# Stack of attention, convolution and gated feed-forward layers over 256 tokens

A Trainium2 kernel in raw Bass, and a series of changes to it. Each change is traced through the code, then its result is given.

Each phase (norm, mix, ffn, add or post) is written once per engine, and counting semaphores order the engines. Weights stream as numbered units: the sync queue loads unit n into one of three `raw` slots, the scalar engine makes the high part in one of six `w_hi` slots, the vector engine subtracts to make `w_lo`, and the tensor engine multiplies in three passes and increments `unit_used`. In `ffn`, gate and up results alternate between banks 4, 5 and banks 6, 7; the scalar engine applies `Silu`, the vector engine forms the product `f_p`, and its two parts `f_hi` and `f_lo` feed the down projection, which accumulates in banks 0 to 3. In the mixers, queries and keys are kept channel-major, scores go through `s_buf` to an `Exp` with row sums, and the transposed weights multiply the values. The loop waits add a multiple of the turn to a static count, two per turn for chunks, six per turn for units, and 32 per turn on `raw_in`, where each load adds 16.

## The inputs

The reference program's inputs, by name, type and shape:

~~~text
x: float32 [1, 256, 1024]
norm1_g: float32 [1, 1024]
w_in: float32 [1, 1024, 2560]
glu_b: float32 [1, 1024]
q_norm_g: float32 [1, 64]
k_norm_g: float32 [1, 64]
dw_w: float32 [1, 31, 512]
dw_b: float32 [1, 512]
conv_ln_g: float32 [1, 512]
conv_ln_b: float32 [1, 512]
w_out: float32 [1, 1024, 1024]
norm2_g: float32 [1, 1024]
w_gate: float32 [1, 1024, 2816]
w_up: float32 [1, 1024, 2816]
w_down: float32 [1, 2816, 1024]
norm_g_2: float32 [2, 6, 1024]
ffn_wg_2: float32 [2, 2, 1024, 2816]
ffn_wu_2: float32 [2, 2, 1024, 2816]
ffn_wd_2: float32 [2, 2, 2816, 1024]
even_w_in_2: float32 [1, 1024, 3368]
even_w_out_2: float32 [1, 1024, 1024]
even_lambda_2: float32 [1, 4, 64]
even_subln_2: float32 [1, 128]
odd_w_in_2: float32 [1, 1024, 3072]
odd_w_out_2: float32 [1, 1024, 1024]
odd_rel_bias_2: float32 [1, 16, 320]
~~~

## The kernel

This version passes the check below. Parts that the changes do not touch are left out, as marked.

~~~python
import math
from contextlib import ExitStack
import numpy as np
import concourse.bass as bass
from concourse import mybir
F32 = mybir.dt.float32
F32R = mybir.dt.float32r
ALU = mybir.AluOpType
ACT = mybir.ActivationFunctionType
AX = mybir.AxisListType
P = 128
S = 256
T = S // P
D = 1024
KT = D // P
FF = 2816
UC = 256
UNIT = KT * UC
CHUNKS = FF // UC
HW = 512
RAWS = 3
SLOTS = 6
LEAD = SLOTS - 1
TAPS = 31
EPS = 1e-6
NEG = -1e30
TAKEN = -3e38
TOPK = 64
LAMBDA_INIT = 0.8 - 0.6 * math.exp(-0.3 * 0)
WS = 9984
def host_tables():
    def rope(dim):
        inv = (np.float32(10000.0) ** (-np.arange(0, dim, 2, dtype=np.float32) / np.float32(dim))).astype(np.float32)
        ang = np.arange(S, dtype=np.float32)[:, None] * inv[None, :]
        c, s = np.cos(ang).astype(np.float32), np.sin(ang).astype(np.float32)
        return np.concatenate([c, c, -s, s], axis=1)
# ... lines 37 to 46 left out
def build(nc, a, out, phases):
    stack = ExitStack()
    with stack:
        def sb(name, shape, dt=F32):
            return stack.enter_context(nc.sbuf_tensor(name, shape, dt))
        def sem(name):
            return stack.enter_context(nc.semaphore(name))
# ... lines 54 to 74 left out
        bank = [stack.enter_context(nc.psum_tensor(f"bank{i}", [P, 512], F32)) for i in range(8)]
        def wv(at, *shape):
            n = int(np.prod(shape))
            v = ws[:, at:at + n]
            if len(shape) == 1:
                return v
            names = "abcd"[:len(shape)]
            return v.rearrange(f"p ({' '.join(names)}) -> p {' '.join(names)}",
                               **{c: s for c, s in zip(names, shape)})
        xn = wv(0, T, D)
        junk = wv(2048, D)
        f_s = wv(3072, 2, 512)
        f_p = wv(4096, 2, 512)
        p_rows, w_rows = wv(5120, P), wv(5248, P)
        lam_in, qk_g = wv(5376, 256), wv(5632, 2, 64)
        t1, t2, qr, qsq = wv(0, 512), wv(512, 512), wv(1024, 2, T, UC), wv(2048, 512)
        s_buf, p_buf, pt_buf = wv(0, 2, 384), wv(768, 2, 384), wv(1536, 2, 384)
        def heads64(buf, h):
            return buf[64 * (h % 2):64 * (h % 2) + 64, h // 2, :]
        def attention_plan(heads, q, k, v, o, mask, h0, bias=False):
            return dict(heads=heads, q=q, k=k, v=v, o=o, mask=mask, h0=h0, bias=bias, scale=1.0 if bias else 0.125,
                        mx=st[:, 48:48 + 2 * heads], nmax=st[:, 80:80 + 2 * heads], sum=st[:, 112:112 + 2 * heads])
        def table_mask(base):
            return lambda h, t: base[:, 0:128] if t == 0 else base[:, 128:384]
        h0 = 0
        for ph in phases:
            if ph["kind"] != "mix":
                continue
            if ph["which"] == "first":
                q, k, v = wv(5752, 4, S), wv(6776, 4, S), wv(7800, T, HW)
                V = dict(sig=wv(2560, 4, S), o=wv(2560, T, HW), hpad=wv(3584, 4, S + TAPS - 1), sq=wv(3584, 4, S),
                         acc=wv(4728, 4, S), cen=wv(0, 4, S), var=wv(1024, S), sw=wv(5752, 4, S), z=wv(6776, 4, S), v=v)
                V["L"] = attention_plan(8, lambda h, q=q: heads64(q, h), lambda h, k=k: heads64(k, h),
                                        lambda h, kt, v=v: v[:, kt, 64 * h:64 * h + 64],
                                        lambda h, t: bank[t][:, 64 * h:64 * h + 64], table_mask(masks[:, 0:384]), h0)
                h0 += 8
                w = a["w_in"][0]
                ph["units"] = ([(w, 3 * HW + HW + UC * i, UC, ("glu_g", i)) for i in range(2)]
                               + [(w, 3 * HW + UC * i, UC, ("glu_a", i)) for i in range(2)]
                               + [(w, HW + UC * i, UC, ("rope", 64, k[:, 2 * i:2 * i + 2, :], 1)) for i in range(2)]
                               + [(w, UC * i, UC, ("rope", 64, q[:, 2 * i:2 * i + 2, :], 0)) for i in range(2)]
                               + [(w, 2 * HW + UC * i, UC, ("v", v[:, :, UC * i:UC * (i + 1)])) for i in range(2)])
                ph["w_out"] = a["w_out"][0]
            elif ph["which"] == "even":
# ... lines 119 to 122 left out
                V = dict(iq=iq, ik=ik, rel=wv(768, 2, 384), sc=wv(0, 384), sel=sel, iw=wv(9856, T, 8),
# ... lines 124 to 134 left out
                two = lambda c0, dst: [(w, c0 + UC * i, UC, ("rope", 64, dst[:, 2 * i:2 * i + 2, :], None)) for i in range(2)]
                val = lambda c0, dst: [(w, c0 + UC * i, UC, ("v", dst[:, :, UC * i:UC * (i + 1)])) for i in range(2)]
                ph["units"] = ([(w, 6 * HW, UC, ("rope", 32, iq, None)), (w, 6 * HW + UC, 40, ("tail", 32, ik, None))]
                               + two(at, bq) + two(at + HW, bk) + two(0, aq) + two(HW, ak) + val(2 * HW, av) + val(at + 2 * HW, bv))
                ph["w_out"] = a["even_w_out_2"][0]
            else:
                q, k, v = wv(2304, 8, S), wv(4352, 8, S), wv(6400, T, D)
                bias = wv(8448, 3, 384)
                V = dict(bias=bias, o=wv(2304, T, D))
                def reversed_bias(h, t):
                    b = bias[:, h % 3, 0:128] if t == 0 else bias[:, h % 3, 128:384]
                    n = b.shape[1]
                    return bass.AP(b.tensor, b.offset + n - 1, [list(b.ap[0]), [-1, n]])
                V["L"] = attention_plan(16, lambda h: heads64(q, h), lambda h: heads64(k, h),
                                        lambda h, kt: v[:, kt, 64 * h:64 * h + 64],
                                        lambda h, t: bank[2 * t + h // 8][:, 64 * (h % 8):64 * (h % 8) + 64], reversed_bias, h0, bias=True)
                h0 += 16
                w = a["odd_w_in_2"][0]
                ph["units"] = ([(w, UC * i, UC, ("c", q[:, 2 * i:2 * i + 2, :], 0.125)) for i in range(4)]
                               + [(w, D + UC * i, UC, ("c", k[:, 2 * i:2 * i + 2, :])) for i in range(4)]
                               + [(w, 2 * D + UC * i, UC, ("v", v[:, :, UC * i:UC * (i + 1)])) for i in range(4)])
                ph["w_out"] = a["odd_w_out_2"][0]
            ph["views"] = V
        raw_in = [sem(f"raw_in{i}") for i in range(RAWS)]
        setup_in = [sem(f"setup_in{i}") for i in range(3)]
        x_in = sem("x_in")
        hi_done = sem("hi_done")
        lo_done = sem("lo_done")
        unit_used = sem("unit_used")
        consts_set = sem("consts_set")
        params_T = sem("params_T")
        params_ok = sem("params_ok")
        x_ready = sem("x_ready")
        sq_done = sem("sq_done")
# ... lines 169 to 214 left out
        for ph in phases:
# ... lines 216 to 220 left out
            elif ph["kind"] == "mix":
                ph["left"] = []
                for j, u in enumerate(ph["units"]):
                    widths[n_units + j] = u[2]
                    uses[j % 4] += 1
                    ph["left"].append(uses[j % 4])
                n_units += len(ph["units"]) + 4
            ph["after"] = n_units
        N_UNITS = n_units
        GLU_B, DW_B, LN_G, LN_B = 64, 72, 76, 80
        def col_src(w, c0, nc_=UC):
            return w.rearrange("(k p) n -> p k n", p=P)[:, :, bass.ds(c0, nc_)]
        def row_src(w, r0):
            return w[bass.ds(r0, UC), :].rearrange("(r p) n -> p r n", p=P)
        def raw_view(n, w, by_rows=False):
            v = raw[:, n % RAWS, 0:KT * w]
            return v.rearrange("p (r n) -> p r n", r=2) if by_rows else v.rearrange("p (k n) -> p k n", k=KT)
        block = stack.enter_context(nc.Block())
        @block.sync
        def _(sp):
            def load(n, src, width=UC, by_rows=False, turn=0):
                if n >= RAWS or not isinstance(turn, int):
                    sp.wait_ge(lo_done, n - RAWS + 1 + SLOTS * turn)
                sp.dma_start(raw_view(n, width, by_rows), src).then_inc(raw_in[n % RAWS], 16)
            for ph in phases:
                n = ph["n0"]
                if ph["kind"] == "mix":
                    for w, c0, width, _ in ph["units"]:
                        load(n, col_src(w, c0, width), width)
                        n += 1
                    for r in range(4):
                        load(n, row_src(ph["w_out"], r * UC), by_rows=True)
                        n += 1
                elif ph["kind"] == "ffn":
                    load(n, col_src(ph["wg"], 0))
                    load(n + 1, col_src(ph["wu"], 0))
                    with sp.Fori(0, CHUNKS // 2) as i:
                        for j in range(2):
                            m = n + 2 + 3 * j
                            c0 = i * (2 * UC) + (1 + j) * UC
                            load(m, col_src(ph["wg"], c0), turn=i)
                            load(m + 1, col_src(ph["wu"], c0), turn=i)
                            load(m + 2, row_src(ph["wd"], i * (2 * UC) + j * UC), by_rows=True, turn=i)
                    load(n + 3 * CHUNKS - 1, row_src(ph["wd"], FF - UC), by_rows=True)
            sp.wait_ge(out_done, 16)
        @block.scalar
        def _(act):
            seen = {}
            def nx(s, k=1):
                seen[id(s)] = seen.get(id(s), 0) + k
                return seen[id(s)]
            cur = [0]
            def split_hi(n, width=UC, turn=0):
                act.wait_ge(raw_in[n % RAWS], 16 * (n // RAWS + 1) + turn * (16 * SLOTS // RAWS))
                if n >= SLOTS or not isinstance(turn, int):
                    act.wait_ge(unit_used, n - SLOTS + 1 + turn * SLOTS)
                w = KT * width
                nc.scalar.activation(w_hi[:, n % SLOTS, 0:w], raw[:, n % RAWS, 0:w], ACT.Copy).then_inc(hi_done, 1)
            def split_to(n):
                while cur[0] < min(n, N_UNITS):
                    split_hi(cur[0], widths.get(cur[0], UC))
                    cur[0] += 1
            def norm(ph):
                act.wait_ge(x_ready, nx(x_ready))
                for t in range(T):
                    if t:
                        act.wait_ge(sq_done, seen[id(sq_done)])
                    nc.scalar.activation(junk, x_sb[:, t, :], ACT.Square, accum_out=st[:, t:t + 1]).then_inc(sq_done, 1)
                    nx(sq_done)
                for k in range(KT):
                    if k % 2 == 0:
                        act.wait_ge(x_T, nx(x_T))
                    g = ph["g"] * KT + k
                    nc.scalar.activation(t_hi[:, k, :], bank[4 + k // 2][:, (k % 2) * S:(k % 2 + 1) * S], ACT.Copy,
                                         scale=p_col[:, g:g + 1]).then_inc(t_hi_ok, 1)
            def post_squares(ph):
                act.wait_ge(unit_used, ph["after"])
                for i in range(2 * T):
                    if i:
                        act.wait_ge(sq_done, seen[id(sq_done)])
                    nc.scalar.activation(junk[:, 0:512], bank[i][:, :], ACT.Square, accum_out=st[:, 4 + i:5 + i]).then_inc(sq_done, 1)
                    nx(sq_done)
            def ffn(ph):
                n0 = ph["n0"]
                def chunk(s, c, turn=0):
                    act.wait_ge(unit_used, s + 1 + turn * SLOTS)
                    nc.scalar.activation(f_s[:, c % 2, :], bank[4 + 2 * (c % 2)][:, :], ACT.Silu).then_inc(silu_done, 1)
                    act.wait_ge(prod_done, CHUNKS * ph["f"] + c + 1 + turn * 2)
                    nc.scalar.activation(f_hi[:, c % 2, :], f_p[:, c % 2, :], ACT.Copy).then_inc(prodhi_done, 1)
                split_to(n0 + 5)
                chunk(n0, 0)
                whole = CHUNKS // 2 if ph["n0"] + 3 * CHUNKS < N_UNITS else CHUNKS // 2 - 1
                with act.Fori(0, whole) as i:
                    for j in range(2):
                        for u in range(3):
                            split_hi(n0 + 5 + 3 * j + u, turn=i)
                        chunk(n0 + 2 + 3 * j, 1 + j, turn=i)
                cur[0] = n0 + 5 + 6 * whole
                for c in range(1 + 2 * whole, CHUNKS):
                    split_to(n0 + 3 * c + 5)
                    chunk(n0 + 3 * c - 1, c)
            def keep_rope(role):
                r = nx(rope_T) - 1
                act.wait_ge(rope_T, r + 1)
                n = S if role[0] == "tail" else 2 * S
                src = bank[4 + r % 4][:, 0:n]
                if role[0] != "tail":
                    src = src.rearrange("p (a s) -> p a s", a=2)
                nc.scalar.activation(role[2], src, ACT.Copy).then_inc(rope_kept, 1)
            def keep_unit(ph, j):
                act.wait_ge(unit_used, ph["n0"] + j + 1)
                nc.scalar.activation(ph["units"][j][3][1], bank[j % 4][:, :].rearrange("p (a s) -> p a s", a=2), ACT.Copy,
                                     scale=(ph["units"][j][3] + (1.0,))[2])\
                    .then_inc(bank_free[j % 4], 1)
            def keep_pt(L, h):
                act.wait_ge(pt_done, L["h0"] + h + 1)
                if h >= 2:
                    act.wait_ge(o_done, L["h0"] + h - 1)
                nc.scalar.activation(pt_buf[:, h % 2, :], bank[6 + h % 2][:, 0:384], ACT.Copy).then_inc(pt_kept, 1)
            def attention(L):
                for h in range(L["heads"]):
                    act.wait_ge(nmax_ok, L["h0"] + h + 1)
                    if h >= 2:
                        act.wait_ge(pt_done, L["h0"] + h - 1)
                    for t, (lo, hi) in enumerate(((0, 128), (128, 384))):
                        c = 2 * h + t
                        nc.scalar.activation(p_buf[:, h % 2, lo:hi], s_buf[:, h % 2, lo:hi], ACT.Exp, scale=L["scale"],
                                             bias=L["nmax"][:, c:c + 1], accum_out=L["sum"][:, c:c + 1]).then_inc(p_done, 1)
                    if h >= 1:
                        keep_pt(L, h - 1)
                keep_pt(L, L["heads"] - 1)
            def out_hi(banks):
                for j, b in enumerate(banks):
                    act.wait_ge(o_T, nx(o_T))
                    nc.scalar.activation(t_hi[:, 2 * j:2 * j + 2, :], bank[b][:, :].rearrange("p (a s) -> p a s", a=2),
                                         ACT.Copy).then_inc(t_hi_ok, 1)
            def project(ph):
                roped_before = None
# ... lines 359 to 379 left out
            def mix_first(ph):
                V = ph["views"]
# ... lines 382 to 387 left out
                for ct in range(4):
                    nc.scalar.activation(V["sw"][:, ct, :], V["z"][:, ct, :], ACT.Silu, scale=p_col[:, LN_G + ct:LN_G + ct + 1],
                                         bias=p_col[:, LN_B + ct:LN_B + ct + 1]).then_inc(swish_ok, 1)
                act.wait_ge(swish_ok, 4)
                nc.scalar.activation(t_hi[:, 4:8, :], V["sw"], ACT.Copy).then_inc(t_hi_ok, 1)
                out_hi((6, 7))
            def mix_even(ph):
                V = ph["views"]
# ... lines 396 to 407 left out
            def mix_odd(ph):
                project(ph)
                attention(ph["views"]["L"])
                nx(o_ready)
                out_hi((4, 5, 6, 7))
            for t in range(T):
                act.dma_start(x_sb[:, t, :], a["x"][0, t * P:(t + 1) * P, :]).then_inc(x_in, 16)
            act.wait_ge(lam_sum, 1)
            nc.scalar.activation(st[:, 22:24], st[:, 20:22], ACT.Exp).then_inc(lam_exp, 1)
            act.wait_ge(params_T, 2)
            nc.scalar.activation(p_col[:, :], bank[0][:, 0:P], ACT.Copy).then_inc(params_ok, 1)
            nc.scalar.activation(tap_col[:, :], bank[1][:, 0:P], ACT.Copy).then_inc(params_ok, 1)
            act.wait_ge(params_ok, 2)
            for ph in phases:
# ... lines 422 to 432 left out
        def _(pool):
            seen = {}
            def nx(s, k=1):
                seen[id(s)] = seen.get(id(s), 0) + k
                return seen[id(s)]
            nc.gpsimd.memset(minus_half[:, :], -0.5).then_inc(consts_set, 1)
            nc.gpsimd.memset(mean_w[:, :], 1.0 / HW).then_inc(consts_set, 1)
            nc.gpsimd.memset(ws[:, 5120:5376], 0.0).then_inc(consts_set, 1)
            pool.wait_ge(consts_set, 3)
            pool.dma_start(ident[:, :], a["ident_tab"]).then_inc(setup_in[0], 16)
            for src, r0, nr in a["param_rows"]:
                pool.dma_start(p_rows[r0:r0 + nr, :], src).then_inc(setup_in[0], 16)
            pool.dma_start(w_rows[0:4 * TAPS, :], a["dw_w"][0].rearrange("t (c p) -> (t c) p", p=P)).then_inc(setup_in[0], 16)
            pool.dma_start(rope[:, :, :], a["rope_tab"].rearrange("(t p) c -> p t c", p=P)).then_inc(setup_in[1], 16)
            for i, name in enumerate(("q_norm_g", "k_norm_g")):
                pool.dma_start(qk_g[:, i, :], a[name][0, :].partition_broadcast(P)).then_inc(setup_in[1], 16)
            pool.dma_start(lam_in, a["even_lambda_2"][0].rearrange("a b -> (a b)").partition_broadcast(P)).then_inc(setup_in[1], 16)
            pool.dma_start(masks[:, :], a["mask_tab"]).then_inc(setup_in[1], 16)
            pool.dma_start(subln[:, :], a["even_subln_2"][0, :].partition_broadcast(P)).then_inc(setup_in[1], 16)
            def inv_root(v):
                pool.wait_ge(ms_ready, nx(ms_ready))
                nc.gpsimd.tensor_tensor(v, v, minus_half[:, 0:1].broadcast_to([P, v.shape[1]]), ALU.pow).then_inc(rstd_ready, 1)
            posts = [ph for ph in phases if ph["kind"] == "post"]
            if posts:
                pool.dma_start(g_row[:, :], posts[0]["row"].partition_broadcast(P)).then_inc(grow_in, 16)
            n_post = 0
            x_turn = 1
            for ph in phases:
                if ph["kind"] == "norm":
                    inv_root(st[:, 2:4])
                elif ph["kind"] == "add":
                    x_turn += 1
                elif ph["kind"] == "post":
                    inv_root(st[:, 8:10])
                    x_turn += 1
                    n_post += 1
                    if n_post < len(posts):
                        pool.wait_ge(x_ready, x_turn)
                        pool.dma_start(g_row[:, :], posts[n_post]["row"].partition_broadcast(P)).then_inc(grow_in, 16)
                elif ph["which" if ph["kind"] == "mix" else "kind"] == "first":
                    for r in range(4):
                        inv_root(st[:, 32 + 8 * (r % 2):40 + 8 * (r % 2)])
                    inv_root(ph["views"]["var"])
                elif ph["kind"] == "mix" and ph["which"] == "even":
                    inv_root(st[:, 32:40])
                elif ph["kind"] == "mix":
                    bias, L = ph["views"]["bias"], ph["views"]["L"]
                    for lo in (0, 128):
                        nc.gpsimd.memset(bias[0:64, :, lo:lo + 64], NEG).then_inc(bias_set, 1)
                    for h in range(16):
                        if h >= 3:
                            pool.wait_ge(nmax_ok, L["h0"] + h - 2)
                        for c in range(4):
                            row = a["odd_rel_bias_2"][0, h, 0:1]
                            src = bass.AP(row.tensor, row.offset, [[1, 64], [1, 64 * (c + 1)]])
                            end = (128, 384)[c // 2]
                            pool.dma_start(bias[64 * (c % 2):64 * (c % 2) + 64, h % 3, end - 64 * (c + 1):end], src)\
                                .then_inc(bias_in[h % 3], 16)
        @block.tensor
        def _(pe):
            seen = {}
            def nx(s, k=1):
                seen[id(s)] = seen.get(id(s), 0) + k
                return seen[id(s)]
            def three(o, lh, ll, rh, rl, start, stop):
                nc.tensor.matmul(o, lh, rh, start=start, stop=False)
                nc.tensor.matmul(o, lh, rl, start=False, stop=False)
                return nc.tensor.matmul(o, ll, rh, start=False, stop=stop)
            def w_cols(n, width=UC):
                v = [w[:, n % SLOTS, 0:KT * width].rearrange("p (k n) -> p k n", k=KT) for w in (w_hi, w_lo)]
                return v
            def by_channels(n, b, turn=0):
                pe.wait_ge(lo_done, n + 1 + turn * SLOTS)
                wh, wl = w_cols(n)
                for c in range(2):
                    for k in range(KT):
                        mm = three(bank[b][:, c * S:(c + 1) * S], wh[:, k, c * P:(c + 1) * P], wl[:, k, c * P:(c + 1) * P],
                                   t_hi[:, k, :], t_lo[:, k, :], k == 0, k == KT - 1)
                mm.then_inc(unit_used, 1)
            def by_tokens(n, b, width=UC):
                pe.wait_ge(lo_done, n + 1)
                wh, wl = w_cols(n, width)
                for t in range(T):
                    for k in range(KT):
                        mm = three(bank[b][:, t * UC:t * UC + width], t_hi[:, k, t * P:(t + 1) * P], t_lo[:, k, t * P:(t + 1) * P],
                                   wh[:, k, :], wl[:, k, :], k == 0, k == KT - 1)
                mm.then_inc(unit_used, 1)
            def by_rows(n, lh, ll, first=False, last=False, turn=0):
                pe.wait_ge(lo_done, n + 1 + turn * SLOTS)
                wh, wl = [w[:, n % SLOTS, :].rearrange("p (r n) -> p r n", r=2) for w in (w_hi, w_lo)]
                for r in range(2):
                    for t in range(T):
                        for h in range(2):
                            mm = three(bank[2 * t + h][:, :], lh(r, t), ll(r, t), wh[:, r, h * 512:(h + 1) * 512],
                                       wl[:, r, h * 512:(h + 1) * 512], first and r == 0, last and r == 1)
                mm.then_inc(unit_used, 1)
            def norm(ph):
                for t in range(T):
                    pe.wait_ge(xn_ready, nx(xn_ready))
                    for k in range(KT):
                        mm = nc.tensor.transpose(bank[4 + k // 2][:, (k % 2) * S + t * P:(k % 2) * S + (t + 1) * P],
                                                 xn[:, t, k * P:(k + 1) * P], ident[:, :])
                        if t == 1 and k % 2 == 1:
                            mm.then_inc(x_T, 1)
                pe.wait_ge(t_lo_ok, nx(t_lo_ok, KT))
            def ffn(ph):
                n0, c0 = ph["n0"], CHUNKS * ph["f"]
                for b in range(4):
                    for h in range(2):
                        nc.tensor.matmul(bank[b][:, h * 256:(h + 1) * 256], zero_r[:, 0:P], zero_r[:, :], start=h == 0, stop=False)
                def down(n, c, turn=0, last=False):
                    pe.wait_ge(prodlo_done, c0 + c + 1 + turn * 2)
                    by_rows(n, lambda r, t: f_hi[:, c % 2, r * S + t * P:r * S + (t + 1) * P],
                            lambda r, t: f_lo[:, c % 2, r * S + t * P:r * S + (t + 1) * P], turn=turn, last=last)
                by_channels(n0, 4)
                by_channels(n0 + 1, 5)
                with pe.Fori(0, CHUNKS // 2) as i:
                    for j in range(2):
                        b = 4 + 2 * ((1 + j) % 2)
                        pe.wait_ge(prod_done, c0 + j + i * 2)
                        by_channels(n0 + 2 + 3 * j, b, i)
                        by_channels(n0 + 3 + 3 * j, b + 1, i)
                        down(n0 + 4 + 3 * j, j, i)
                down(n0 + 3 * CHUNKS - 1, CHUNKS - 1, last=True)
            def turn_rope(role):
                r = nx(roped) - 1
                pe.wait_ge(roped, r + 1)
                if r >= 4:
                    pe.wait_ge(rope_kept, r - 3)
                for p in range(1 if role[0] == "tail" else 2):
                    for t in range(T):
                        mm = nc.tensor.transpose(bank[4 + r % 4][:, p * S + t * P:p * S + (t + 1) * P],
                                                 qr[:, r % 2, t, p * P:(p + 1) * P], ident[:, :])
                mm.then_inc(rope_T, 1)
            def project(ph):
                before = None
                for j, (_, _, width, role) in enumerate(ph["units"]):
                    if ph["left"][j] > 1:
                        pe.wait_ge(bank_free[j % 4], ph["left"][j] - 1)
                    if role[0] in ("glu_g", "glu_a", "c"):
                        by_channels(ph["n0"] + j, j % 4)
# ... lines 574 to 578 left out
                for j in range(len(ph["units"]) - 4, len(ph["units"])):
                    pe.wait_ge(bank_free[j % 4], ph["left"][j])
                if id(roped) in seen:
                    pe.wait_ge(rope_kept, seen[id(roped)])
            def attention(L):
                H = L["heads"]
                def scores(h):
                    if h >= 2:
                        pe.wait_ge(nmax_ok, L["h0"] + h - 1)
                    b = bank[4 + h % 2]
                    q, k = L["q"](h), L["k"](h)
                    nc.tensor.matmul(b[:, 0:128], q[:, 0:128], k[:, 0:128], start=True, stop=True)
                    nc.tensor.matmul(b[:, 128:384], q[:, 128:256], k[:, 0:256], start=True, stop=True).then_inc(s_done, 1)
                def turn(h):
                    pe.wait_ge(p_done, 2 * (L["h0"] + h + 1))
                    if h >= 2:
                        pe.wait_ge(pt_kept, L["h0"] + h - 1)
                    for i in range(3):
                        mm = nc.tensor.transpose(bank[6 + h % 2][:, i * P:(i + 1) * P], p_buf[:, h % 2, i * P:(i + 1) * P], ident[:, :])
                    mm.then_inc(pt_done, 1)
                def values(h):
                    pe.wait_ge(pt_kept, L["h0"] + h + 1)
                    pt = pt_buf
                    o0, o1 = L["o"](h, 0), L["o"](h, 1)
                    nc.tensor.matmul(o0, pt[:, h % 2, 0:128], L["v"](h, 0), start=True, stop=True)
                    nc.tensor.matmul(o1, pt[:, h % 2, 128:256], L["v"](h, 0), start=True, stop=False)
                    nc.tensor.matmul(o1, pt[:, h % 2, 256:384], L["v"](h, 1), start=False, stop=True).then_inc(o_done, 1)
# ... lines 606 to 612 left out
            def out_turn(src, banks):
                for j, b in enumerate(banks):
                    for c in range(2):
                        for t in range(T):
                            mm = nc.tensor.transpose(bank[b][:, c * S + t * P:c * S + (t + 1) * P], src(2 * j + c, t), ident[:, :])
                    mm.then_inc(o_T, 1)
            def out_proj(ph, n_lo):
                pe.wait_ge(t_lo_ok, nx(t_lo_ok, n_lo))
                n = ph["n0"] + len(ph["units"])
                for u in range(4):
                    by_rows(n + u, lambda r, t: t_hi[:, 2 * u + r, t * P:(t + 1) * P],
                            lambda r, t: t_lo[:, 2 * u + r, t * P:(t + 1) * P], first=u == 0, last=u == 3)
            def mix_first(ph):
                V = ph["views"]
                project(ph)
                attention(V["L"])
                pe.wait_ge(conv_ok, 4)
                for ct in range(4):
                    mm = nc.tensor.matmul(bank[4][:, 0:S], mean_w[:, :], V["acc"][:, ct, :], start=ct == 0, stop=ct == 3)
                mm.then_inc(mean_ok, 1)
                pe.wait_ge(sq4_ok, 1)
                for ct in range(4):
                    mm = nc.tensor.matmul(bank[5][:, 0:S], mean_w[:, :], V["sq"][:, ct, :], start=ct == 0, stop=ct == 3)
                mm.then_inc(var_ok, 1)
                pe.wait_ge(o_ready, nx(o_ready))
                out_turn(lambda k, t: V["o"][:, t, k * P:(k + 1) * P], (6, 7))
                out_proj(ph, 3)
            def mix_even(ph):
                V = ph["views"]
                project(ph)
                for h in range(8):
                    if h >= 4:
                        pe.wait_ge(idx_relu, h - 3)
                    q = V["iq"][32 * (h % 4):32 * (h % 4) + 32, h // 4, :]
                    k = V["ik"][32 * (h % 4):32 * (h % 4) + 32, :]
                    nc.tensor.matmul(bank[4 + h % 4][:, 0:128], q[:, 0:128], k[:, 0:128], start=True, stop=True)
                    nc.tensor.matmul(bank[4 + h % 4][:, 128:384], q[:, 128:256], k, start=True, stop=True).then_inc(idx_done, 1)
                pe.wait_ge(idx_relu, 8)
                attention(V["LA"])
                pe.wait_ge(o_ready, nx(o_ready))
                attention(V["LB"])
                pe.wait_ge(o_ready, nx(o_ready))
                out_turn(lambda k, t: (V["oa"] if k < 4 else V["ob"])[:, t, (k % 4) * P:(k % 4 + 1) * P], (4, 5, 6, 7))
                out_proj(ph, 4)
            def mix_odd(ph):
                V = ph["views"]
                project(ph)
                attention(V["L"])
                pe.wait_ge(o_ready, nx(o_ready))
                out_turn(lambda k, t: V["o"][:, t, k * P:(k + 1) * P], (4, 5, 6, 7))
                out_proj(ph, 4)
            pe.wait_ge(setup_in[0], 16 * (len(a["param_rows"]) + 2))
            nc.tensor.transpose(bank[0][:, 0:P], p_rows[:, :], ident[:, :]).then_inc(params_T, 1)
            nc.tensor.transpose(bank[1][:, 0:P], w_rows[:, :], ident[:, :]).then_inc(params_T, 1)
            pe.wait_ge(params_ok, 2)
            pe.wait_ge(dve_step, 1)
            for ph in phases:
                if ph["kind"] == "norm":
# ... lines 671 to 676 left out
        def _(dve):
            seen = {}
            def nx(s, k=1):
                seen[id(s)] = seen.get(id(s), 0) + k
                return seen[id(s)]
            steps = [0]
            def step(ins):
                steps[0] += 1
                ins.then_inc(dve_step, 1)
                return steps[0]
            def link(ins):
                dve.wait_ge(dve_step, step(ins))
            cur = [0]
            def split_lo(n, width=UC, turn=0):
                dve.wait_ge(hi_done, n + 1 + turn * SLOTS)
                w = KT * width
                nc.vector.tensor_tensor(w_lo[:, n % SLOTS, 0:w], raw[:, n % RAWS, 0:w], w_hi[:, n % SLOTS, 0:w].bitcast(F32),
                                        ALU.subtract).then_inc(lo_done, 1)
            def split_to(n):
                while cur[0] < min(n, N_UNITS):
                    split_lo(cur[0], widths.get(cur[0], UC))
                    cur[0] += 1
            def norm(ph):
                dve.wait_ge(sq_done, nx(sq_done, T))
                nc.vector.tensor_scalar(st[:, 2:4], st[:, 0:2], 1.0 / D, EPS, ALU.mult, ALU.add).then_inc(ms_ready, 1)
                dve.wait_ge(rstd_ready, nx(rstd_ready))
                for t in range(T):
                    nc.vector.tensor_scalar(xn[:, t, :], x_sb[:, t, :], st[:, 2 + t:3 + t], None, ALU.mult).then_inc(xn_ready, 1)
                for k in range(KT):
                    if k % 2 == 0:
                        dve.wait_ge(t_hi_ok, nx(t_hi_ok, 2))
                    g = ph["g"] * KT + k
                    nc.vector.scalar_tensor_tensor(out=t_lo[:, k, :], in0=bank[4 + k // 2][:, (k % 2) * S:(k % 2 + 1) * S],
                                                   scalar=p_col[:, g:g + 1], in1=t_hi[:, k, :].bitcast(F32),
                                                   op0=ALU.mult, op1=ALU.subtract).then_inc(t_lo_ok, 1)
            def add(ph):
                dve.wait_ge(unit_used, ph["after"])
                for t in range(T):
                    for h in range(2):
                        xv = x_sb[:, t, h * 512:(h + 1) * 512]
                        ins = nc.vector.tensor_tensor(xv, bank[2 * t + h][:, :], xv, ALU.add)
                ins.then_inc(x_ready, 1)
            def post(ph):
                dve.wait_ge(sq_done, nx(sq_done, 2 * T))
                sy = st[:, 4:8].rearrange("p (t h) -> p t h", h=2)
                link(nc.vector.tensor_tensor(st[:, 8:10], sy[:, :, 0], sy[:, :, 1], ALU.add))
                nc.vector.tensor_scalar(st[:, 8:10], st[:, 8:10], 1.0 / D, EPS, ALU.mult, ALU.add).then_inc(ms_ready, 1)
                dve.wait_ge(rstd_ready, nx(rstd_ready))
                dve.wait_ge(grow_in, nx(grow_in, 16))
# ... lines 726 to 733 left out
            def ffn(ph):
                n0, c0 = ph["n0"], CHUNKS * ph["f"]
                def chunk(s, c, turn=0):
                    b = c % 2
                    dve.wait_ge(silu_done, c0 + c + 1 + turn * 2)
                    dve.wait_ge(unit_used, s + 1 + turn * SLOTS)
                    nc.vector.tensor_tensor(f_p[:, b, :], bank[5 + 2 * b][:, :], f_s[:, b, :], ALU.mult).then_inc(prod_done, 1)
                    dve.wait_ge(prodhi_done, c0 + c + 1 + turn * 2)
                    nc.vector.tensor_tensor(f_lo[:, b, :], f_p[:, b, :], f_hi[:, b, :].bitcast(F32), ALU.subtract)\
                        .then_inc(prodlo_done, 1)
# ... lines 744 to 787 left out
            def attention(L, between=None):
                for h in range(L["heads"]):
                    dve.wait_ge(s_done, L["h0"] + h + 1)
                    if h >= 2:
                        dve.wait_ge(p_done, 2 * (L["h0"] + h - 1))
                    if L["bias"]:
                        dve.wait_ge(bias_in[h % 3], 64 * (h // 3 + 1))
# ... lines 795 to 804 left out
            def inverse_sums(L):
                dve.wait_ge(o_done, L["h0"] + L["heads"])
                link(nc.vector.reciprocal(L["sum"], L["sum"]))
                return L["sum"]
            def out_lo(banks):
                for j, b in enumerate(banks):
                    dve.wait_ge(t_hi_ok, nx(t_hi_ok))
                    nc.vector.tensor_tensor(t_lo[:, 2 * j:2 * j + 2, :], bank[b][:, :].rearrange("p (a s) -> p a s", a=2),
                                            t_hi[:, 2 * j:2 * j + 2, :].bitcast(F32), ALU.subtract).then_inc(t_lo_ok, 1)
            def heads_out(L, o, per_bank):
                rs = inverse_sums(L).rearrange("p (h t) -> p h t", t=T)
                G = L["heads"] // per_bank
                for t in range(T):
                    for g in range(G):
                        ins = nc.vector.tensor_tensor(
                            o[:, t, g * HW:(g + 1) * HW].rearrange("p (h d) -> p h d", d=64),
                            bank[G * t + g][:, :].rearrange("p (h d) -> p h d", d=64),
                            rs[:, g * 8:(g + 1) * 8, t].unsqueeze(2).broadcast_to([P, 8, 64]), ALU.mult)
                return ins
            def mix_first(ph):
                V = ph["views"]
# ... lines 826 to 906 left out
            def mix_even(ph):
                V = ph["views"]
# ... lines 909 to 914 left out
                LA, LB = V["LA"], V["LB"]
# ... lines 916 to 931 left out
                link(nc.vector.tensor_reduce(st[:, 32:40], V["osq"].rearrange("p t (h d) -> p (t h) d", d=128), AX.X, ALU.add))
                nc.vector.tensor_scalar(st[:, 32:40], st[:, 32:40], 1.0 / 128, EPS, ALU.mult, ALU.add).then_inc(ms_ready, 1)
                dve.wait_ge(rstd_ready, nx(rstd_ready))
                oa = V["oa"].rearrange("p t (h d) -> p (t h) d", d=128)
# ... lines 936 to 939 left out
            def mix_odd(ph):
                V = ph["views"]
                for j in range(len(ph["units"])):
                    split_to(ph["n0"] + j + LEAD)
                dve.wait_ge(bias_set, 2)
                attention(V["L"])
                heads_out(V["L"], V["o"], 8).then_inc(o_ready, 1)
                out_lo((4, 5, 6, 7))
# ... lines 948 to 952 left out
            for i in range(2):
                ins = nc.vector.tensor_tensor_reduce(out=t1[:, 64 * i:64 * i + 64], in0=lam_in[:, 128 * i:128 * i + 64],
                                                     in1=lam_in[:, 128 * i + 64:128 * i + 128], scale=1.0, scalar=0.0,
                                                     op0=ALU.mult, op1=ALU.add, accum_out=st[:, 20 + i:21 + i])
            ins.then_inc(lam_sum, 1)
            dve.wait_ge(lam_exp, 1)
            link(nc.vector.tensor_tensor(st[:, 24:25], st[:, 22:23], st[:, 23:24], ALU.subtract))
            nc.vector.tensor_scalar(st[:, 24:25], st[:, 24:25], LAMBDA_INIT, None, ALU.add)
            for i in range(2):
                g = qk_g[:, i, :].unsqueeze(1).broadcast_to([P, T, 64])
                nc.vector.tensor_tensor(qk_rope[:, i, :, 0:64], rope[:, :, 0:64], g, ALU.mult)
                nc.vector.tensor_tensor(qk_rope[:, i, :, 64:96], rope[:, :, 64:96], g[:, :, 32:64], ALU.mult)
                ins = nc.vector.tensor_tensor(qk_rope[:, i, :, 96:128], rope[:, :, 96:128], g[:, :, 0:32], ALU.mult)
            link(ins)
            nc.vector.memset(st[:, 101:102], 0.0).then_inc(x_ready, 1)
            for ph in phases:
                if ph["kind"] == "norm":
                    norm(ph)
                elif ph["kind"] == "ffn":
                    ffn(ph)
                elif ph["kind"] == "add":
                    add(ph)
                elif ph["kind"] == "post":
                    post(ph)
                elif ph["kind"] == "mix":
                    {"first": mix_first, "even": mix_even, "odd": mix_odd}[ph["which"]](ph)
_INS = ["x", "norm1_g", "w_in", "glu_b", "q_norm_g", "k_norm_g", "dw_w", "dw_b", "conv_ln_g", "conv_ln_b", "w_out", "norm2_g",
        "w_gate", "w_up", "w_down", "norm_g_2", "ffn_wg_2", "ffn_wu_2", "ffn_wd_2", "even_w_in_2", "even_w_out_2",
        "even_lambda_2", "even_subln_2", "odd_w_in_2", "odd_w_out_2", "odd_rel_bias_2"]
STOP = None
def plan(a):
    def mlp(l, i):
        return dict(kind="ffn", wg=a["ffn_wg_2"][l, i], wu=a["ffn_wu_2"][l, i], wd=a["ffn_wd_2"][l, i])
    def post(l, i, scale):
        return dict(kind="post", row=a["norm_g_2"][l, i, :], scale=scale)
    ph = [dict(kind="norm", g=0), dict(kind="mix", which="first"), dict(kind="add"),
# ... lines 989 to 994 left out
def kernel(**inputs):
# ... lines 996 to 1001 left out
    for name, v in given.items():
        arrays[f"in_{name}"] = v
        a[name] = nc.dram_tensor(f"in_{name}", v.shape, mybir.dt.from_np(v.dtype), kind="ExternalInput").ap()
    out = nc.dram_tensor("out_x", (1, S, D), F32, kind="ExternalOutput").ap()
    def rows(v):
        return v.rearrange("(r p) -> r p", p=P)
# ... lines 1008 to 1015 left out
~~~

## The check

Each version is built for the chip and then run in the instruction-level simulator with its race detector on. The run must end, and the outputs must be finite and agree with the reference within bounds. A version can fail by a data race (a PSUM bank conflict among them), a semaphore race, a deadlock, NaN or inf, wrong values, a read of memory that it has not written, or a refusal by the build. The simulator fills memory that was never written with NaN and refuses most reads of bytes that still belong to an earlier tile.

## Change 1, to the kernel above

~~~diff
--- before.py
+++ after.py
@@ -549,7 +549,7 @@
                 with pe.Fori(0, CHUNKS // 2) as i:
                     for j in range(2):
                         b = 4 + 2 * ((1 + j) % 2)
-                        pe.wait_ge(prod_done, c0 + j + i * 2)
+                        pe.wait_ge(prod_done, 1 + c0 + j + i * 2)
                         by_channels(n0 + 2 + 3 * j, b, i)
                         by_channels(n0 + 3 + 3 * j, b + 1, i)
                         down(n0 + 4 + 3 * j, j, i)
~~~

The change raises by one the count of `prod_done` that the tensor engine awaits in `ffn` before each loop pair of `by_channels` calls. Two things are to be checked: whether the product now awaited can be made without any unit that the tensor engine issues after that wait, and whether the vector engine's increments reach the raised count on every turn, the last included.

Loop step (i, j) fills the gate and up banks of chunk c = 1 + j + 2 * i, so `1 + c0 + j + i * 2` equals `c0` + c and takes in the product of chunk c - 1. Before that wait the tensor engine has issued every unit through n0 + 3c - 2, among them the gate and up units of chunk c - 1. The product reads only `bank[5 + 2 * b]` and `f_s`, which come from those two.

Ahead of that chunk's `Silu` the scalar engine's last split is unit n0 + 3c + 1, which asks for n0 + 3c - 4 used units, all issued already. Later high splits stand behind that chunk's `f_hi`, which itself awaits the product. Nothing behind the wait is needed.

The vector engine adds one to `prod_done` per chunk, and `CHUNKS` is 2816 // 256 = 11. The largest wait, at i = 4 and j = 1, is `c0` + 10, the product of chunk 9. Eleven increments belong to the phase, so every turn's count is reached, and a higher count only orders the bank writes later.

Verdict: it passes the check.

Result: the version passed the check.

## Change 2, to the kernel above

~~~diff
--- before.py
+++ after.py
@@ -92,7 +92,7 @@
         def heads64(buf, h):
             return buf[64 * (h % 2):64 * (h % 2) + 64, h // 2, :]
         def attention_plan(heads, q, k, v, o, mask, h0, bias=False):
-            return dict(heads=heads, q=q, k=k, v=v, o=o, mask=mask, h0=h0, bias=bias, scale=1.0 if bias else 0.125,
+            return dict(heads=heads, q=q, k=k, v=v, o=o, mask=mask, h0=h0, bias=bias, scale=0.125,
                         mx=st[:, 48:48 + 2 * heads], nmax=st[:, 80:80 + 2 * heads], sum=st[:, 112:112 + 2 * heads])
         def table_mask(base):
             return lambda h, t: base[:, 0:128] if t == 0 else base[:, 128:384]
@@ -150,7 +150,7 @@
                                         lambda h, t: bank[2 * t + h // 8][:, 64 * (h % 8):64 * (h % 8) + 64], reversed_bias, h0, bias=True)
                 h0 += 16
                 w = a["odd_w_in_2"][0]
-                ph["units"] = ([(w, UC * i, UC, ("c", q[:, 2 * i:2 * i + 2, :], 0.125)) for i in range(4)]
+                ph["units"] = ([(w, UC * i, UC, ("c", q[:, 2 * i:2 * i + 2, :])) for i in range(4)]
                                + [(w, D + UC * i, UC, ("c", k[:, 2 * i:2 * i + 2, :])) for i in range(4)]
                                + [(w, 2 * D + UC * i, UC, ("v", v[:, :, UC * i:UC * (i + 1)])) for i in range(4)])
                 ph["w_out"] = a["odd_w_out_2"][0]
@@ -329,8 +329,7 @@
                 nc.scalar.activation(role[2], src, ACT.Copy).then_inc(rope_kept, 1)
             def keep_unit(ph, j):
                 act.wait_ge(unit_used, ph["n0"] + j + 1)
-                nc.scalar.activation(ph["units"][j][3][1], bank[j % 4][:, :].rearrange("p (a s) -> p a s", a=2), ACT.Copy,
-                                     scale=(ph["units"][j][3] + (1.0,))[2])\
+                nc.scalar.activation(ph["units"][j][3][1], bank[j % 4][:, :].rearrange("p (a s) -> p a s", a=2), ACT.Copy)\
                     .then_inc(bank_free[j % 4], 1)
             def keep_pt(L, h):
                 act.wait_ge(pt_done, L["h0"] + h + 1)
~~~

The change moves the odd mixer's factor 0.125 from the query copy in `keep_unit` to the scale of `Exp`, for every attention plan. Two things are to be checked: whether the relative bias in `s_buf` still enters the softmax at its full weight beside 0.125 of the query-key product, and whether `nmax` carries the same factor as the scores inside `Exp`.

The odd plan passes `reversed_bias` as its mask, so `s_buf` holds the query-key product plus the relative bias, and `Exp` reads it with `scale=L["scale"]`. The Trainium skill's page "ScalarE: Activation LUTs" gives an activation as func(scale * in + bias), so the scale multiplies all of `s_buf`. In the kernel the query copy carries 0.125 and the plan's scale is 1.0, which makes the exponent 0.125 * qk + b. With the query copied at 1.0 and the plan at 0.125 the exponent is 0.125 * (qk + b), or 0.125 * qk + 0.125 * b. A relative bias of 4 now counts as 0.5. Entries at -1e30 still vanish after the division by eight, so the weights stay finite.

`nmax` enters as the activation's `bias`, one value per row. Its exponential multiplies every weight of the row and the `accum_out` sum by the same number, and `heads_out` multiplies by the reciprocal of that sum, so its factor cancels and cannot give the bias its weight back. All 16 odd heads attend with one eighth of their bias, and the output is wrong.

Verdict: it gives wrong values.

Result: the version gave wrong values.

~~~text
output 0 (1, 256, 1024): relative error 3.484e-02 (under 2e-2 is asked for); farthest at (0, 184, 896): -8.477190971374512 for -11.248567581176758
~~~

## Change 3, to the kernel above

~~~diff
--- before.py
+++ after.py
@@ -150,7 +150,7 @@
                                         lambda h, t: bank[2 * t + h // 8][:, 64 * (h % 8):64 * (h % 8) + 64], reversed_bias, h0, bias=True)
                 h0 += 16
                 w = a["odd_w_in_2"][0]
-                ph["units"] = ([(w, UC * i, UC, ("c", q[:, 2 * i:2 * i + 2, :], 0.125)) for i in range(4)]
+                ph["units"] = ([(w, UC * i, UC, ("c", q[:, 2 * i:2 * i + 2, :])) for i in range(4)]
                                + [(w, D + UC * i, UC, ("c", k[:, 2 * i:2 * i + 2, :])) for i in range(4)]
                                + [(w, 2 * D + UC * i, UC, ("v", v[:, :, UC * i:UC * (i + 1)])) for i in range(4)])
                 ph["w_out"] = a["odd_w_out_2"][0]
~~~

The change drops the factor 0.125 from the role tuples of the odd mixer's query units. Two things are to be checked: whether `keep_unit` still finds a valid scale at index 2 of the shorter tuple, and whether the odd query-key product is still multiplied by 0.125 somewhere before the softmax, given the plan's `scale`.

`keep_unit` takes its scale from `(ph["units"][j][3] + (1.0,))[2]`. The role of a query unit is now `("c", q[:, 2 * i:2 * i + 2, :])`, two entries, so the appended 1.0 stands at index 2. The expression is valid, exactly as it is for the key units, and the four query units are copied out of their banks at a scale of 1.0.

The odd plan is built with `bias=True`, so `scale=1.0 if bias else 0.125` gives 1.0, and the scalar engine's `Exp` runs with `scale=L["scale"]`, also 1.0. The weights carry no factor either, since `split_hi` is a plain `ACT.Copy`. In the kernel the query-key product gets 0.125 from the query copy and 1.0 from `Exp`, together 0.125, which is 1 / sqrt(64) for heads of 64 channels. Here it gets 1.0 times 1.0.

The diff takes one factor out and puts none in. The product enters the softmax eight times too large beside a relative bias of unchanged weight. A logit gap of 1 that comes from the product becomes a gap of 8, all 16 heads are far too sharp, and the output is finite but wrong.

Verdict: it gives wrong values.

Result: the version gave wrong values.

~~~text
output 0 (1, 256, 1024): relative error 8.757e-02 (under 2e-2 is asked for); farthest at (0, 95, 550): 12.709017753601074 for 18.993242263793945
~~~

## Change 4, to the kernel above

~~~diff
--- before.py
+++ after.py
@@ -239,7 +239,7 @@
         @block.sync
         def _(sp):
             def load(n, src, width=UC, by_rows=False, turn=0):
-                if n >= RAWS or not isinstance(turn, int):
+                if n >= RAWS:
                     sp.wait_ge(lo_done, n - RAWS + 1 + SLOTS * turn)
                 sp.dma_start(raw_view(n, width, by_rows), src).then_inc(raw_in[n % RAWS], 16)
             for ph in phases:
@@ -272,7 +272,7 @@
             cur = [0]
             def split_hi(n, width=UC, turn=0):
                 act.wait_ge(raw_in[n % RAWS], 16 * (n // RAWS + 1) + turn * (16 * SLOTS // RAWS))
-                if n >= SLOTS or not isinstance(turn, int):
+                if n >= SLOTS:
                     act.wait_ge(unit_used, n - SLOTS + 1 + turn * SLOTS)
                 w = KT * width
                 nc.scalar.activation(w_hi[:, n % SLOTS, 0:w], raw[:, n % RAWS, 0:w], ACT.Copy).then_inc(hi_done, 1)
@@ -305,7 +305,7 @@
                 def chunk(s, c, turn=0):
                     act.wait_ge(unit_used, s + 1 + turn * SLOTS)
                     nc.scalar.activation(f_s[:, c % 2, :], bank[4 + 2 * (c % 2)][:, :], ACT.Silu).then_inc(silu_done, 1)
-                    act.wait_ge(prod_done, CHUNKS * ph["f"] + c + 1 + turn * 2)
+                    act.wait_ge(prod_done, 1 + CHUNKS * ph["f"] + c + 1 + turn * 2)
                     nc.scalar.activation(f_hi[:, c % 2, :], f_p[:, c % 2, :], ACT.Copy).then_inc(prodhi_done, 1)
                 split_to(n0 + 5)
                 chunk(n0, 0)
@@ -965,6 +965,7 @@
                 ins = nc.vector.tensor_tensor(qk_rope[:, i, :, 96:128], rope[:, :, 96:128], g[:, :, 0:32], ALU.mult)
             link(ins)
             nc.vector.memset(st[:, 101:102], 0.0).then_inc(x_ready, 1)
+            nc.vector.memset(st[:, 102:103], 0.0).then_inc(prod_done, 1)
             for ph in phases:
                 if ph["kind"] == "norm":
                     norm(ph)
~~~

The change drops the loop-turn test from the guards in `load` and `split_hi`, adds an early `prod_done` increment, and raises the scalar engine's `prod_done` wait by one. Two things are to be checked: whether every loop unit's number still passes both guards, and whether the tensor engine, its `prod_done` wait unchanged, overwrites banks 4 to 7 only after their earlier contents are read.

The first mixer has 10 units, and `n_units += len(ph["units"]) + 4` adds 14 before any FFN. In the loops `load` therefore gets m of at least 14 + 2 = 16, and `split_hi` gets n of at least 14 + 5 = 19. Against `RAWS` = 3 and `SLOTS` = 6 both guards are true for every loop unit, and both waits are emitted.

The new memset writes column 102 of `st`, while its neighbour writes column 101, so the two do not overlap. Column 102 also lies in the odd plan's `nmax`, columns 80 to 111, but in the first `norm` the vector engine waits for `rstd_ready`, which answers its own later `ms_ready` increment, so the memset is done long before that mixer. The scalar engine's wait, 1 + 11 * f + c + 1, counts that memset and every product through chunk c, so `f_p` is written before `f_hi` is made.

The tensor engine's unchanged wait before chunk c now covers products only through c - 3. But its `down` of chunk c - 2 comes earlier in program order and waits for `prodlo_done` at `c0` + c - 1. The vector engine adds that count after the product of chunk c - 2, which follows that chunk's `Silu`, so both readers of the banks are finished. At c = 1, banks 6 and 7 hold norm transposes, and `norm` ended by awaiting all eight `t_lo_ok` increments.

Verdict: it passes the check.

Result: the version passed the check.

## Change 5, on top of change 4

~~~diff
--- before.py
+++ after.py
@@ -239,7 +239,7 @@
         @block.sync
         def _(sp):
             def load(n, src, width=UC, by_rows=False, turn=0):
-                if n >= RAWS:
+                if n >= RAWS or not isinstance(turn, int):
                     sp.wait_ge(lo_done, n - RAWS + 1 + SLOTS * turn)
                 sp.dma_start(raw_view(n, width, by_rows), src).then_inc(raw_in[n % RAWS], 16)
             for ph in phases:
@@ -549,7 +549,7 @@
                 with pe.Fori(0, CHUNKS // 2) as i:
                     for j in range(2):
                         b = 4 + 2 * ((1 + j) % 2)
-                        pe.wait_ge(prod_done, c0 + j + i * 2)
+                        pe.wait_ge(prod_done, 1 + c0 + j + i * 2)
                         by_channels(n0 + 2 + 3 * j, b, i)
                         by_channels(n0 + 3 + 3 * j, b + 1, i)
                         down(n0 + 4 + 3 * j, j, i)
~~~

The change restores the loop-turn test in the guard of `load` and raises by one the tensor engine's `prod_done` wait in `ffn`. Two things are to be checked: whether the raised wait, with the early increment counted, asks only for products that earlier units can supply, and whether `load` and `split_hi`, now guarded differently, both still wait for every loop unit before reusing `raw` and `w_hi`.

Step (i, j) of the tensor engine's loop prepares chunk c = 1 + j + 2 * i, so the raised wait asks for 1 + `c0` + c - 1. One of these increments is the setup memset of column 102, `c0` come from earlier FFNs, and c - 1 are the products of chunks 0 to c - 2. The `down` of chunk c - 2, issued one step earlier, already waited for `prodlo_done`, which the vector engine adds after that very product. The count is thus present whenever the wait is reached, and at c = 1 only the memset and earlier FFNs are asked for. At i = 4 and j = 1 it is `c0` + 10 of `c0` + 12 that exist by the phase's end.

The 14 units of the first mixer precede every FFN, so loop units are at least 16 in `load` and at least 19 in `split_hi`. `n >= RAWS or not isinstance(turn, int)` and `n >= SLOTS` are both true. `load` awaits `lo_done` for the unit three back, whose low split follows its high split, so both readers of the `raw` slot are done. `split_hi` awaits `unit_used` for the unit six back, the last user of its `w_hi` slot. A turn adds 6 to either count.

Verdict: it passes the check.

Result: the version passed the check.

## Change 6, on top of change 4

~~~diff
--- before.py
+++ after.py
@@ -272,7 +272,7 @@
             cur = [0]
             def split_hi(n, width=UC, turn=0):
                 act.wait_ge(raw_in[n % RAWS], 16 * (n // RAWS + 1) + turn * (16 * SLOTS // RAWS))
-                if n >= SLOTS:
+                if n >= SLOTS or not isinstance(turn, int):
                     act.wait_ge(unit_used, n - SLOTS + 1 + turn * SLOTS)
                 w = KT * width
                 nc.scalar.activation(w_hi[:, n % SLOTS, 0:w], raw[:, n % RAWS, 0:w], ACT.Copy).then_inc(hi_done, 1)
@@ -549,7 +549,7 @@
                 with pe.Fori(0, CHUNKS // 2) as i:
                     for j in range(2):
                         b = 4 + 2 * ((1 + j) % 2)
-                        pe.wait_ge(prod_done, c0 + j + i * 2)
+                        pe.wait_ge(prod_done, 1 + c0 + j + i * 2)
                         by_channels(n0 + 2 + 3 * j, b, i)
                         by_channels(n0 + 3 + 3 * j, b + 1, i)
                         down(n0 + 4 + 3 * j, j, i)
~~~

The change restores the loop-turn test in the guard of `split_hi` and raises by one the tensor engine's `prod_done` wait in `ffn`. Two things are to be checked: whether `load`, guarded by `n >= RAWS` alone, still waits on `lo_done` before refilling `raw` on every loop turn, and whether the raised wait names a product finished without work queued behind it.

In the FFN loop `load` is called with m = n + 2 + 3 * j, m + 1 and m + 2. The first mixer takes 10 + 4 units ahead of any FFN, so n is at least 14 and m at least 16, and `n >= RAWS` holds for each call. On turn i the unit is m + 6 * i and its `raw` slot is m % 3, because 6 is a multiple of 3. The slot's previous unit is m + 6 * i - 3, and the wait, `lo_done` at m - 2 + 6 * i, is the count that includes it. That low split had waited on `hi_done`, so both readers of `raw` are past. In `split_hi` n is at least 19, so the `unit_used` wait is emitted under either form of guard.

Before chunk c the raised wait asks for `c0` + c. The setup memset gives one, earlier phases `c0`, and products 0 to c - 2 the remaining c - 1. The tensor engine's preceding `down` of chunk c - 2 waited on `prodlo_done`, which the vector engine increments after product c - 2. The awaited product is therefore finished before the wait, and at c = 1 only the memset and earlier phases are asked for.

Verdict: it passes the check.

Result: the version passed the check.
